# A change to a kernel

A Trainium2 kernel in raw Bass. Each change is traced through the code before it is run; then its result is given, and at the end why.

## The inputs

From the reference program:

~~~python
D_MODEL = 1024
BATCH = 1
SEQ = 128
DEPTH = 2
DEC_BATCH = 1
DEC_SEQ = 512
PAST_LEN = 128
GRID_W = 64
HEAD_DIM = 64
N_BRANCH = 4
BRANCH_DIM = D_MODEL // N_BRANCH
NA_HEADS = BRANCH_DIM // HEAD_DIM
NA_WIN_H = 8
NA_WIN_W = 16
NA_QCOLS = 16
NA_KCOLS = 32
SWA_Q_HEADS = BRANCH_DIM // HEAD_DIM
SWA_KV_HEADS = 2
SWA_WINDOW = 128
SWA_BLOCK = 128
FNET_GROUPS = 4
FNET_GROUP_DIM = BRANCH_DIM // FNET_GROUPS
DIFF_HEADS = 4
DIFF_V_DIM = BRANCH_DIM // DIFF_HEADS
DIFF_QK_DIM = DIFF_V_DIM // 2
D_FF = ((-(-8 * D_MODEL // 3)) + 255) // 256 * 256
Q_BLOCK = 128
ROPE_BASE = 10000.0
NORM_EPS = 1e-6
NEG_INF = -1e30
NA_W = NA_HEADS * HEAD_DIM
SWA_QW = SWA_Q_HEADS * HEAD_DIM
SWA_KW = SWA_KV_HEADS * HEAD_DIM
FNET_W = FNET_GROUPS * FNET_GROUP_DIM
DIFF_QKW = DIFF_HEADS * 2 * DIFF_QK_DIM
DIFF_VW = DIFF_HEADS * DIFF_V_DIM
SPLIT_SIZES = (NA_W, NA_W, NA_W, SWA_QW, SWA_KW, SWA_KW, FNET_W, DIFF_QKW, DIFF_QKW, DIFF_VW)
kernel_name = "hybrid_flow_prefix_step"
~~~

The reference program's inputs, by name, type and shape:

~~~text
x_prompt: float32 [1, 128, 1024]
x_sample: float32 [1, 512, 1024]
cache_na_kv: float32 [1, 2, 2, 128, 4, 64]
cache_swa_kv: float32 [1, 2, 2, 128, 2, 64]
cache_diff_kv: float32 [1, 2, 2, 128, 4, 64]
c: float32 [1, 1024]
c_ctx: float32 [1024]
norm1_g: float32 [2, 1024]
norm2_g: float32 [2, 1024]
ada_w: float32 [2, 1024, 6144]
ada_b: float32 [2, 6144]
w_in: float32 [2, 1024, 2304]
na_rpb: float32 [2, 4, 15, 31]
swa_sink: float32 [2, 4]
diff_lambda: float32 [2, 4, 32]
diff_subln_g: float32 [2, 64]
w_branch: float32 [2, 4, 256, 1024]
w_gate: float32 [2, 1024, 4096]
b_gate: float32 [2, 4096]
w_o: float32 [2, 1024, 1024]
w_ffn_in: float32 [2, 1024, 5632]
w_ffn_out: float32 [2, 2816, 1024]
final_norm_g: float32 [1024]
~~~

## The kernel

This version passes the check below. Parts that the changes do not touch are left out, as marked.

~~~python
from contextlib import ExitStack
import math
import numpy as np
import concourse.bass as bass
from concourse import mybir
F32 = mybir.dt.float32
F32R = mybir.dt.float32r
ALU = mybir.AluOpType
ACT = mybir.ActivationFunctionType
AX = mybir.AxisListType
P = 128
DM = 1024
KD = DM // P
NCTX, NLAT = 128, 512
T = NCTX + NLAT
TH = T // 2
TILES = T // P
L = 2
DFF = 2816
HD = 64
GRID_W = 64
PAST = 128
KEYS = NLAT + PAST
# ... lines 24 to 27 left out
NA_Q, SWA_Q, DIFF_Q, NA_K, DIFF_K, SWA_K = 0, 2, 4, 6, 8, 10
IN_A, IN_B = 10, 8
QK = IN_A + 1
V_NA, V_SWA, V_DIFF = 0, 256, 384
NBR = 4
# ... lines 33 to 41 left out
W_IN, GATE, W_O, FF_A, OUT_A, FF_B, OUT_B = range(7)
# ... lines 43 to 50 left out
PAIRS = [("na", t, c) for t in (None, 0, 1, 2, 3) for c in range(2)] + \
        [("swa", t, c) for t in (None, 0, 1, 2, 3) for c in range(2)] + \
        [("df", t, h) for t in (None, 0, 1, 2, 3) for h in range(4)]
NP = len(PAIRS)
F_OF = [sum(1 if k == "df" else 2 for k, _, _ in PAIRS[:p]) for p in range(NP + 1)]
NF = F_OF[NP]
BRANCH_ORDER = (2, 0, 1, 3)
STEPS = KD + 2
TURN_NA, TURN_SWA, TURN_DF = 11, 21, NP
def step_order():
    first = NBR * KD - KD
    jobs = [[(n, k) for k in range(STEPS)] for n in range(N_GATE)]
    order = [step for n in range(first) for step in jobs[n]]
    order += jobs[first][:KD] + jobs[first + 1][:KD] + jobs[first][KD:] + jobs[first + 1][KD:]
    return order + [step for n in range(first + 2, N_GATE) for step in jobs[n]]
def fill_plan():
    order, at, fill = step_order(), 0, {}
# ... lines 68 to 74 left out
    for p in range(1, NP):
        kind, t, _ = PAIRS[p]
        take(p, "a", 1)
        if p in (TURN_NA, TURN_SWA):
            take(p, "x", 2)
        take(p, "b", 1)
        take(p, "z", 2 if t is None else {"na": 4, "swa": 3, "df": 5}[kind])
    left = order.index((N_GATE - KD, KD)) - at
    take(NP, "a", 1)
    take(NP, "z", left - 1 - KD)
    take(NP, "x", KD)
    take(NP + 1, "a", len(order) - at)
# ... lines 87 to 99 left out
def span_of(kind, t):
    if t is None:
        return 0, 0
    if kind != "swa":
        return 0, 4
    lo, hi = max(0, t - 1), min(3, t + 1)
    return lo, hi - lo + 1
V_N1, V_N2, V_ADAB, V_BG, V_SINK, V_SUBG, V_LAM, V_LI, NV = 0, 8, 16, 64, 96, 100, 101, 229, 231
C_ID, C_ONE, C_RS, C_RD, C_CB, C_SB, C_C1, C_S1, NCC = [i * P for i in range(9)]
def build(nc, xT, ada, adb, win, wgu, wo, wff, wfa, wfb, vec, cond, fgv, cst, rope, dft, bias, ckT, cvt,
          yT, okT, ovt):
    with ExitStack() as ctx:
        def sem(name):
            return ctx.enter_context(nc.semaphore(name))
        def at(off, name, shape, dt=F32):
            return nc.alloc_sbuf_tensor_at(name, shape, dt, offset=off)
        where = 16512
        def room(size):
            nonlocal where
            where += -(-size // 32) * 32
            return where - -(-size // 32) * 32
        TB = 4 * T
        a_, b_, c_, e_, d_ = room(QK * TB), room(2 * KD * TB), room(TILES * 640 * 4), room(8 * TB), room(KD * TB)
        pts_, ck_ = room(2 * TB), room(5 * PAST * 4)
        prob_, sp_, cv_, bt_ = room(2 * (KEYS + 1) * 4), room(2 * (KEYS + 1) * 4), room(640 * 4), room(2 * KEYS * 4)
        x = at(a_, "x", [P, KD, T])
        sqacc = at(a_ + (KD + 1) * TB, "sqacc", [P, T])
        qk = at(a_, "qk", [P, QK, T])
        H = at(b_, "H", [P, 2, KD, T], F32R)
        adae = at(b_, "adae", [P, 2 * AG_E, 4, KD * P])
        V = at(c_, "V", [P, TILES, 640])
        G = at(c_, "G", [P, 2, FA, T], F32R)
        BR = at(e_, "BR", [P, 2, 4, T], F32R)
        dfs = at(e_, "dfs", [P, 4, 2 * NLAT])
        mg = at(d_, "mg", [P, KD, T])
        xn = mg
        ft, ftp = at(d_, "ft", [P, 2, 2, NLAT]), at(d_ + 16 * NLAT, "ftp", [P, 2, 2, NCTX])
        fs = at(d_, "fs", [P, 2, NS])
        rp = [at(e_ + 2 * TB, "rp0", [P, 2, NLAT]), at(e_ + 6 * TB, "rp1", [P, 2, NLAT])]
        pts, ck = at(pts_, "pts", [P, 2, KEYS]), at(ck_, "ck", [P, 5, PAST])
        prob, sp = at(prob_, "prob", [P, 2, KEYS + 1]), at(sp_, "sp", [P, 2, KEYS + 1])
        cv, bt = at(cv_, "cv", [P, 640]), at(bt_, "bt", [P, 2, KEYS])
        sm = at(prob_, "sm", [P, 4, KD * P])
# ... lines 143 to 148 stand in the diff
        wst = at(room(2 * FA * P * 4), "wst", [P, 2, FA * P])
        wr = at(room(4 * FA * P * 4), "wr", [P, 2, 2, FA * P], F32R)
        con = at(room(NCC * 4), "con", [P, NCC])
        cds = at(room(KD * 32 * 4), "cds", [P, KD, 32])
        vc = at(room(NV * 4), "vc", [P, NV])
        cd = at(room(KD * 2 * 4), "cd", [P, KD, 2])
        fg = at(room(KD * 4), "fg", [P, KD])
        mod = at(room(48 * 2 * 4), "mod", [P, 48, 2])
        am = at(room(2 * KD * 2 * 4), "am", [P, 2, KD, 2])
        st = at(room(96 * 4), "st", [P, 96])
        assert where <= 229344, where
        nm, rs, rv = st[:, 0:4], st[:, 4:8], st[:, 64:72]
# ... lines 161 to 164 left out
        xs = nc.dram_tensor("xs", (P, KD, T), F32, kind="Internal").ap()
        lp = [ctx.enter_context(nc.psum_tensor(f"lp{i}", [P, 2, 512], F32)) for i in range(2)]
        ss = [ctx.enter_context(nc.psum_tensor(f"ss{i}", [P, 2, 512], F32)) for i in range(2)]
        sflat = [t[:, :, :].rearrange("p a b -> p (a b)") for t in ss]
# ... lines 169 to 178 left out
        ld_ck, ld_cv = sem("ld_ck"), sem("ld_cv")
# ... lines 180 to 183 left out
        lin = [sem(f"lin{i}") for i in range(2)]
# ... lines 185 to 187 left out
        br_hi, br_lo = sem("br_hi"), sem("br_lo")
# ... lines 189 to 194 left out
        a_own, v_own = sem("a_own"), sem("v_own")
        sq = sem("sq")
        sqs = sem("sqs")
        nsum = sem("nsum")
        nrt = sem("nrt")
        inverse = sem("inverse")
        nbc = sem("nbc")
        cond_ready = sem("cond_ready")
        mods, mod_out = sem("mods"), sem("mod_out")
        mods_half, ld_c2 = sem("mods_half"), sem("ld_c2")
        HK = KD // 2
# ... lines 206 to 211 stand in the diff
        bt_done = sem("bt_done")
        fin = sem("fin")
        SPLITS = (KD, KD, KD, FA, FB)
        SP0 = [sum(SPLITS[:i]) for i in range(6)]
        PER_SPL = SP0[5]
        PER_VF = 1 + KD
        S_H1, S_MG, S_H2, S_GA, S_GB = range(5)
        HI0, PER_HI = {S_MG: 0, S_GA: KD, S_GB: KD + FA}, KD + FA + FB
        PER_BR = 2 * NBR
        N_DF = sum(1 for k, _, _ in PAIRS if k == "df")
        def gate0(l):
            return 1 + l * PER_DR + D0[GATE]
        NHALF = KEYS // 2
        FOUR_AT = 12
        def four_rows(p):
            kind, t, _ = PAIRS[p]
            return kind == "df" and t is not None
# ... lines 229 to 234 stand in the diff
            last = SLOTS[stage] // 2 - 1
            if not isinstance(j, int) or j < last:
                return l, stage, j + 1, s
            return (l, stage + 1, 0, s) if stage < OUT_B else (l + 1, W_IN, 0, s) if l + 1 < L else None
        WARM = 22, 5
        ident, ones = con[:, C_ID:C_ID + P], con[:, C_ONE:C_ONE + P]
        class Own:
            def __init__(self, eng, s):
                self.eng, self.s, self.n = eng, s, 0
# ... lines 244 to 248 left out
            def step(self, ins):
                self.mark(ins)
                self.wait()
        M_BR = 2
        def merged(i, k):
            return BR[:, i, k, :] if k < M_BR else H[:, i, k, :]
# ... lines 255 to 263 left out
        TURNS = [(c, C_RS) for c in (SWA_Q, SWA_Q + 1, SWA_K)] + [(c, C_RD) for c in (DIFF_Q, DIFF_Q + 1, DIFF_K, DIFF_K + 1)]
        block = ctx.enter_context(nc.Block())
        @block.sync
        def _(sy):
            for started in (*w_lo, *lin, *drained):
# ... lines 269 to 283 left out
            def pair_bias(l, p):
                kind, t, c = PAIRS[p]
                if kind == "na" and t is not None:
                    for u in range(2):
                        if p > 2:
                            sy.wait_ge(s_pre, 2 * (l * NP + p - 1) + u + 1)
                        sy.dma_start(bt[:, u, :], bias[l, t, 2 * c + u]).then_inc(ld_b[u], 16)
                elif kind == "swa" and t is not None and c == 0:
                    lo, n = span_of(kind, t)
                    before = (9, 9, 13, 15)[t]
                    sy.wait_ge(s_pre, 2 * (l * NP + before) + 2)
                    sy.dma_start(bt[:, t % 2, NLAT - n * P:NLAT], bias[l, t, 4, :, lo * P:(lo + n) * P]).then_inc(ld_b[t % 2], 16)
                    sy.dma_start(bt[:, t % 2, NLAT:KEYS], bias[l, t, 4, :, NLAT:KEYS]).then_inc(ld_b[t % 2], 16)
# ... lines 297 to 307 left out
            for l in range(L):
                for c in range(2, IN_A + IN_B):
# ... lines 310 to 314 left out
                    if c == 6:
                        sy.wait_ge(lin[0], 1 + l * PER_DR + 1)
# ... lines 317 to 321 left out
                sy.dma_start(cv[:], cvt[l]).then_inc(ld_cv, 16)
# ... lines 323 to 326 left out
                for s in range(2):
                    sy.wait_ge(drained[s], gate0(l))
# ... lines 329 to 331 left out
                sy.dma_start(ovt[l], V[:, 0, :]).then_inc(st_k, 16)
                ahead = 2
                for p in range(NP + 1):
                    if p >= 2 and p + 1 < NP:
                        pair_bias(l, p + 1)
                    if p == FOUR_AT:
                        sy.wait_ge(s_ready, 2 * (l * NP + 10))
                        sy.wait_ge(st_k, 16 * 6 * (l + 1))
                        sy.wait_ge(roped, (l + 1) * len(TURNS))
                        for c in range(2):
                            for to, at_ in ((0, HD), (HD, 0)):
                                a, b = slice(to, to + HD), slice(at_, at_ + HD)
                                sy.dma_start(qk[a, NA_Q + c, NCTX:T], qk[b, DIFF_Q + c, NCTX:T]).then_inc(ld_s, 16)
                                sy.dma_start(qk[a, NA_K + c, 0:NLAT - NHALF], qk[b, DIFF_K + c, NCTX + NHALF:T]).then_inc(ld_s, 16)
                                sy.dma_start(qk[a, NA_K + c, NLAT - NHALF:NHALF], ckT[l, b, 3 + c, :]).then_inc(ld_s, 16)
# ... lines 347 to 349 left out
                sy.wait_ge(s_ready, 2 * NP * (l + 1))
# ... lines 351 to 359 left out
                sy.wait_ge(lin[1], gate0(l) + N_GATE)
# ... lines 361 to 381 left out
                for stage, src in ((OUT_A, wfa), (FF_B, wff), (OUT_B, wfb)):
                    j0 = 0
                    if stage == OUT_B and l + 1 < L:
# ... lines 385 to 387 left out
                        sy.wait_ge(lin[1], 1 + l * PER_DR + D0[OUT_B])
# ... lines 389 to 413 left out
        def _(pe):
            def product(out, w, act, k, first, last):
                for i, (wi, ai) in enumerate(((0, 0), (0, 1), (1, 0))):
                    for h in range(2):
                        mm = pe.matmul(out[:, h, 0:TH], w[wi], act[:, ai, k, h * TH:(h + 1) * TH],
# ... lines 419 to 422 left out
            def chunk(l, stage, j, s, act, kk, ready=None, halfway=None):
                pe.wait_ge(drained[s], 1 + l * PER_DR + D0[stage] + j)
                for n, k in enumerate(kk):
# ... lines 426 to 429 left out
                    mm = product(lp[s], weight_unit(s, n), BR if stage == W_O and k < M_BR else act, k, n == 0, n == len(kk) - 1)
                mm.then_inc(lin[s], 1)
# ... lines 432 to 435 left out
            def first_pair(l, stage, ready, behind_tile={}):
# ... lines 437 to 440 left out
                for k, s in [(k, s) for k in range(both) for s in range(2)] + [(k, s) for s in range(2) for k in range(both, KD)]:
                    if s == 0:
                        pe.wait_ge(split, l * PER_SPL + SP0[ready] + k + 1)
                    mm = product(lp[s], weight_unit(s, k), H, k, k == 0, k == KD - 1)
                    if k == KD - 1:
                        mm.then_inc(lin[s], 1)
# ... lines 447 to 450 left out
            def fill(l, p, place):
                for n, k in FILL.get((p, place), ()):
                    s = n % 2
                    if k < KD:
                        if k == 0:
                            weights(l, GATE, n // 2, s)
                            pe.wait_ge(drained[0], gate0(l) + n)
                        mm = product(lp[0], weight_unit(s, k), H, k, k == 0, k == KD - 1)
                        if k == KD - 1:
                            mm.then_inc(lin[0], 1)
                    else:
                        if k == KD:
                            pe.wait_ge(drained[1], gate0(l) + n)
                            pe.wait_ge(br_lo, l * PER_BR + 2 * (n // KD) + 2)
                        mm = product(lp[1], weight_unit(s, k), BR, 2 * (n // KD % 2) + k - KD, k == KD, k == STEPS - 1)
                        if k == STEPS - 1:
                            mm.then_inc(lin[1], 1)
            def modulate(rows, units, q):
                for k in range(4):
                    for j in range(4):
                        mm = pe.matmul(rows[32 * j:32 * j + 32, 0, 0:GQ], cds[:, 4 * q + k, :], units[k][:, j * GQ:(j + 1) * GQ],
                                       start=(q == 0 and k == 0), stop=(q == 1 and k == 3))
                mm.then_inc(ada_round, 1)
            def turn_group(n, col):
                pe.wait_ge(grow_out, n)
                for h in range(2):
                    mm = pe.transpose(sflat[1][:, col + h * P:col + h * P + P], grow[:, h * P:h * P + P], ident)
                mm.then_inc(group_turned, 1)
            def norm_sum(n):
# ... lines 480 to 484 left out
                for t in range(TILES):
                    mm = pe.matmul(ss[0][:, 0, t:t + 1], tmp[:, 3, t * P:(t + 1) * P], ones[:, 0:1], start=False,
                                   stop=(t == TILES - 1))
                mm.then_inc(nsum, 1)
            def norm_spread(n):
                pe.wait_ge(inverse, n + 1)
                for t in range(TILES):
                    mm = pe.transpose(sflat[0][:, t * P:(t + 1) * P], rt[:, t:t + 1].to_broadcast([P, P]), ident)
                mm.then_inc(nbc, 1)
            def unit(p, u):
                kind, t, c = PAIRS[p]
                if kind == "na":
                    return NA_Q + c, NA_K + c, 64 * u, 64, c
                if kind == "swa":
                    return SWA_Q + c, SWA_K, 64 * u, 64, 2
                return DIFF_Q + c // 2, DIFF_K + c // 2, (c % 2) * 64 + 32 * u, 32, 3 + c // 2
            def scores(l, p):
# ... lines 502 to 504 left out
                else:
                    pe.wait_ge(pt_out, l * NF + F_OF[p])
                if 1 <= p <= len(TURNS):
                    pe.wait_ge(rot_read, l * len(TURNS) + p)
                if p == TURN_NA - 1:
                    pe.wait_ge(roped, (l + 1) * len(TURNS))
                if p == 2:
                    pe.wait_ge(ld_ck, 16 * (l + 1))
                lo, n = span_of(kind, t)
                q0 = 0 if t is None else NCTX + t * P
                if four_rows(p):
                    pe.wait_ge(ld_s, 16 * 12 * (l + 1))
                    for u in range(2):
                        qc, kc, r, m, _ = unit(p, u)
                        pe.matmul(sflat[u][:, NLAT - NHALF:NLAT], qk[r:r + m, qc, q0:q0 + P],
                                  qk[r:r + m, kc, NCTX:NCTX + NHALF], start=True, stop=True)
                    pe.wait_ge(o_out, l * NF + F_OF[p])
                    for u in range(2):
                        _, _, r, m, _ = unit(p, u)
                        r = (r + HD) % P
                        pe.matmul(sflat[u][:, NLAT:NLAT + NHALF], qk[r:r + m, NA_Q + c // 2, q0:q0 + P],
                                  qk[r:r + m, NA_K + c // 2, 0:NHALF], start=True, stop=True).then_inc(s_ready, 1)
                    return
                if n:
                    for u in range(2):
                        qc, kc, r, m, _ = unit(p, u)
                        pe.matmul(sflat[u][:, NLAT - n * P:NLAT], qk[r:r + m, qc, q0:q0 + P],
                                  qk[r:r + m, kc, NCTX + lo * P:NCTX + (lo + n) * P], start=True, stop=True)
                if p:
                    pe.wait_ge(o_out, l * NF + F_OF[p])
                for u in range(2):
                    qc, kc, r, m, cc = unit(p, u)
                    pe.matmul(sflat[u][:, NLAT:KEYS], qk[r:r + m, qc, q0:q0 + P],
                              qk[r:r + m, kc, 0:NCTX] if t is None else ck[r:r + m, cc, :], start=True, stop=True)\
                        .then_inc(s_ready, 1)
            def turn_probs(l, p):
                kind, t, c = PAIRS[p]
                _, n = span_of(kind, t)
                for u in range(F_OF[p + 1] - F_OF[p]):
                    if kind == "df":
                        pe.wait_ge(s_comb, combs(l, p))
                    else:
# ... lines 547 to 556 stand in the diff
                    if l * NF + f >= 2:
                        pe.wait_ge(o_out, l * NF + f - 1)
                    if t is not None:
                        pe.wait_ge(ld_cv, 16 * (l + 1))
                    v0 = {"na": V_NA + (2 * c + u) * HD, "swa": V_SWA + u * HD, "df": V_DIFF + c * HD}[kind]
                    for j in range(4 - n, 5):
                        val = V[:, 0, v0:v0 + HD] if t is None else \
                            cv[:, v0:v0 + HD] if j == 4 else V[:, 1 + lo + j - (4 - n), v0:v0 + HD]
                        mm = pe.matmul(sflat[f % 2][:, KEYS:KEYS + HD], pts[:, f % 2, j * P:(j + 1) * P], val,
                                       start=(j == 4 - n), stop=(j == 4))
                    mm.then_inc(pv_done, 1)
            def turn_branch(l, p):
                for c in range(2):
                    for t in range(TILES):
                        mm = pe.transpose(sflat[c][:, t * P:(t + 1) * P], otm[:, t, c * P:(c + 1) * P], ident)
                    mm.then_inc(bt_done, 1)
# ... lines 573 to 579 left out
            for l in range(L):
# ... lines 581 to 601 left out
                for c in range(IN_A + IN_B):
# ... lines 603 to 612 left out
                    elif c > 1:
                        weights(l, W_IN, c // 2, s)
                        chunk(l, W_IN, c // 2, s, H, range(KD), halfway=turn_late if g is not None else None)
                    if c > IN_A:
# ... lines 617 to 621 left out
                        for t in range(TILES):
                            mm = pe.transpose(sflat[1][:, t * P:(t + 1) * P], tmp[:, 2 + b, t * P:(t + 1) * P], ident)
                        mm.then_inc(turned, 1)
# ... lines 625 to 630 left out
                for c in range(2):
                    pe.wait_ge(v_out, l * NV_TM + NV_TM - 1 + c)
                    for kc in range(4):
                        for i in range(2):
                            pe.matmul(ss[c][:, i, 0:NS], FU[:, 1 + kc, c * P:(c + 1) * P],
                                      dfs[:, kc, i * NLAT:i * NLAT + NS], start=(kc == 0), stop=(kc == 3))
                    for i in range(2):
                        mm = pe.matmul(ss[c][:, i, NLAT - P:NLAT], FU[:, 0, c * P:(c + 1) * P],
                                       con[:, C_C1 + i * P:C_C1 + (i + 1) * P], start=True, stop=True)
                    mm.then_inc(f1, 1)
                for s in range(2):
                    pe.wait_ge(drained[s], gate0(l))
# ... lines 643 to 648 left out
                for c in range(2):
                    for i in range(2):
                        mm = pe.matmul(ss[0][:, c, NLAT - P:NLAT], con[:, C_CB + i * P:C_CB + (i + 1) * P], ftp[:, c, i, :],
                                       start=(i == 0), stop=(i == 1))
                mm.then_inc(f3, 1)
                for p in range(NP + 1):
                    if p:
                        turn_probs(l, p - 1)
                    fill(l, p, "a")
                    if 1 <= p <= len(TURNS):
                        pe.wait_ge(pt_out, l * NF + F_OF[p - 1] + 1)
                        n = p - 1
# ... lines 661 to 670 stand in the diff
                    if p < NP:
                        scores(l, p)
                    fill(l, p, "z")
                pe.wait_ge(sub_d, l + 1)
                turn_branch(l, NP)
                fill(l, NP, "x")
                fill(l, NP + 1, "a")
                for s in range(2):
                    weights(l, W_O, 0, s)
# ... lines 680 to 737 left out
        def _(act):
            own = Own(act, a_own)
# ... lines 740 to 742 left out
            def weight_hi(at):
                if at is None:
# ... lines 745 to 749 left out
                if stage == GATE and j:
                    act.wait_ge(lin[1], gate0(l) + 2 * j + s - 1)
                elif stage == W_O and isinstance(j, int) and j == 0:
                    act.wait_ge(lin[1], gate0(l) + N_GATE - 1 + s)
                else:
                    act.wait_ge(lin[s], 1 + l * PER_DR + D0[stage] + j)
                act.activation(wr[:, s, 0, 0:w], wst[:, s, 0:w], ACT.Copy).then_inc(w_hi[s], 1)
# ... lines 757 to 759 left out
            def normed_hi(n, shift, kk=range(KD)):
                for k in kk:
                    act.wait_ge(norm_x, n * KD + k + 1)
                    act.activation(H[:, 0, k, 0:NCTX], xn[:, k, 0:NCTX], ACT.Identity, bias=mod[:, shift + k, 0:1])
                    act.activation(H[:, 0, k, NCTX:T], xn[:, k, NCTX:T], ACT.Identity, bias=mod[:, shift + k, 1:2])\
                        .then_inc(h_hi, 1)
            def gate_tanh(l, jobs):
                for n in jobs:
                    act.wait_ge(lin[0], gate0(l) + n + 1)
                    act.wait_ge(drained[1], gate0(l) + n - 1)
                    i = V_BG + job(n)[2]
                    act.activation(halves(tmp[:, 2 + n % 2, :]), lp[0][:, :, 0:TH], ACT.Tanh,
                                   bias=vc[:, i:i + 1], scale=0.5).then_inc(drained[0], 1)
            def exps(l, p):
                kind, t, c = PAIRS[p]
                _, n = span_of(kind, t)
                lo = NLAT - n * P
                for u in range(2):
                    g = 2 * (l * NP + p) + u
                    act.wait_ge(s_pre, g + 1)
                    if p:
                        act.wait_ge(t_done, l * NF + min(F_OF[p - 1] + u + 1, F_OF[p]))
                    q = g % 4
                    if kind == "swa":
                        src, hi = sp[:, u, lo:KEYS + 1], KEYS + 1
                    elif kind == "na" and n:
                        src, hi = sp[:, u, lo:KEYS], KEYS
                    else:
                        at_ = first_score(p)
                        src, hi = sflat[u][:, at_:at_ + KEYS - lo], KEYS
                    act.activation(prob[:, u, lo:hi], src, ACT.Exp, bias=nm[:, q:q + 1],
                                   scale=SC_DIFF if kind == "df" else 1.0, accum_out=rs[:, q:q + 1]).then_inc(s_exp, 1)
            def probs_out(l, p):
                kind, t, c = PAIRS[p]
                lo = NLAT - span_of(kind, t)[1] * P
                for u in range(F_OF[p + 1] - F_OF[p]):
                    f = F_OF[p] + u
                    act.wait_ge(t_done, l * NF + f + 1)
                    if l * NF + f >= 2:
                        act.wait_ge(pv_done, l * NF + f - 1)
# ... lines 800 to 807 stand in the diff
            act.activation(cds[:, :, 0:2], tmp[:, 2, 0:2 * KD].rearrange("p (k c) -> p k c", c=2), ACT.Copy)\
                .then_inc(cond_wide, 1)
            act.wait_ge(cond_wide, 1)
            def root_table():
                act.activation(st[:, 84:85], epst, ACT.Sqrt)
            root_table()
            act.wait_ge(ld_x, 16)
            for k in range(KD):
                if k >= 2:
                    act.wait_ge(sqs, k - 1)
                act.activation(tmp[:, 2 + k % 2, :], x[:, k, :], ACT.Square).then_inc(sq, 1)
            def grow_copy(rows, n):
# ... lines 820 to 822 left out
                act.activation(grow[:], rows[:, 0, 0:GQ], ACT.Copy).then_inc(grow_out, 1)
            for l in range(L):
# ... lines 825 to 843 left out
                for c in range(IN_A + IN_B):
                    s = c % 2
                    act.wait_ge(lin[s], 1 + l * PER_DR + c // 2 + 1)
                    if c < IN_A or c == IN_A + NV_TM:
                        to = qk[:, c if c < IN_A else SWA_K, :]
                    else:
                        to = tmp[:, 2 + s, :]
                        if l * NV_TM + c - IN_A - 1 > 0:
                            act.wait_ge(turned, l * NV_TM + c - IN_A - 1)
                    act.activation(halves(to), lp[s][:, :, 0:TH], ACT.Copy, scale=SC_HEAD if c < DIFF_Q else 1.0)\
# ... lines 854 to 860 left out
                own.step(act.activation(bg, bg, ACT.Copy, scale=0.5))
                act.wait_ge(f1, 2 * l + 1)
                act.activation(ft[:, 0, :, 0:NS], ss[0][:, :, 0:NS], ACT.Copy)
                act.activation(ftp[:, 0, :, :], ss[0][:, :, NLAT - P:NLAT], ACT.Copy).then_inc(f2, 1)
                act.wait_ge(f3, l + 1)
                for c in range(2):
                    act.activation(fs[:, c, :], ss[1][:, c, 0:NS], ACT.Copy, scale=(NLAT * HD) ** -0.5).then_inc(f_sin, 1)
                for c in range(2):
                    act.wait_ge(f4, 2 * l + c + 1)
                    act.activation(BR[:, 0, c, :], tmp[:, c, :], ACT.Copy).then_inc(br_hi, 1)
                for p in range(NP + 1):
                    if p:
# ... lines 873 to 879 stand in the diff
                        for place in "axb":
                            jobs_hi(l, ups_in(p, place))
# ... lines 882 to 887 stand in the diff
                branch_hi(l, 3, vc[:, V_SUBG:V_SUBG + 1])
                gate_tanh(l, gates_in(NP, "x"))
                def merged_hi(kk):
                    for k in kk:
                        act.wait_ge(v_f, l * PER_VF + 1 + k + 1)
                        act.activation(merged(0, k), mg[:, k, :], ACT.Copy, scale=0.5).then_inc(a_hi, 1)
                for n, k in FILL[NP + 1, "a"]:
                    if k == KD - 1:
                        gate_tanh(l, [n])
# ... lines 897 to 903 left out
                def squares(stage, j, n):
                    for s in range(2):
                        act.wait_ge(drained[s], 1 + l * PER_DR + D0[stage] + j + 1)
                        act.wait_ge(sqs, n * SQS + 2 * j + s - 1)
                        act.activation(tmp[:, 2 + s, :], x[:, 2 * j + s, :], ACT.Square).then_inc(sq, 1)
# ... lines 909 to 917 left out
                for ff, out, n, f0, sg in ((FF_A, OUT_A, FA, 0, S_GA), (FF_B, OUT_B, FB, FA, S_GB)):
                    def hidden(i, s):
                        act.wait_ge(lin[0], 1 + l * PER_DR + D0[ff] + i + 1)
                        act.activation(halves(tmp[:, 2 + s, :]), lp[0][:, :, 0:TH], ACT.Silu).then_inc(drained[0], 1)
# ... lines 922 to 924 left out
                        act.activation(G[:, 0, i, :] if isinstance(i, int) else G[:, 0, bass.ds(i, 1), :]
                                       .rearrange("p a t -> p (a t)"), tmp[:, s, :], ACT.Copy).then_inc(a_hi, 1)
# ... lines 927 to 951 left out
        def _(ve):
            own = Own(ve, v_own)
# ... lines 954 to 957 left out
            def sum_square(n, k, k2):
                ve.wait_ge(sq, n * SQ + k + 1)
                ve.tensor_tensor(sqacc[:], sqacc[:], tmp[:, 2 + k2, :], ALU.add).then_inc(sqs, 1)
                ve.wait_ge(sqs, n * SQS + k + 1)
            def normed(n, which, shift, k0=0, k1=KD, behind_first=None):
                def over_rms(k):
                    for a, b, c in ((0, NCTX, 0), (NCTX, T, 1)):
                        m = ve.scalar_tensor_tensor(out=xn[:, k, a:b], in0=x[:, k, a:b], scalar=am[:, which, k, c:c + 1],
                                                    in1=sflat[0][:, a:b], op0=ALU.mult, op1=ALU.mult)
# ... lines 967 to 982 left out
            def weight_lo(at):
# ... lines 984 to 989 left out
                ve.tensor_tensor(wr[:, s, 1, 0:w], wst[:, s, 0:w], wr[:, s, 0, 0:w].bitcast(F32), ALU.subtract).then_inc(w_lo[s], 1)
# ... lines 991 to 999 left out
            def residual(l, stage, j, s, gate):
                ve.wait_ge(lin[s], 1 + l * PER_DR + D0[stage] + j + 1)
                k = 2 * j + s
                for a, b, c in ((0, NCTX, 0), (NCTX, TH, 1), (TH, T, 1)):
                    h = a // TH
                    m = ve.scalar_tensor_tensor(out=x[:, k, a:b], in0=lp[s][:, h, a - h * TH:b - h * TH],
                                                scalar=mod[:, gate + 2 * j + s, c:c + 1], in1=x[:, k, a:b],
                                                op0=ALU.mult, op1=ALU.add)
# ... lines 1008 to 1010 left out
            def turned_rows(col):
                return sflat[1][:, col:col + GQ].rearrange("p (h j r) -> p j h r", h=2, j=4)
            def modulation(first, n, turned_groups, col, read=None):
# ... lines 1014 to 1019 left out
                if read is None:
                    own.step(m)
                else:
                    m.then_inc(read, 1)
            def merge(l, jobs):
                for n in jobs:
                    b, kd, _ = job(n)
                    ve.wait_ge(lin[1], gate0(l) + n + 1)
                    ve.wait_ge(drained[0], gate0(l) + n + 1)
                    gate, up = halves(tmp[:, 2 + n % 2, :]), lp[1][:, :, 0:TH]
                    first, last = n < KD, n >= (NBR - 1) * KD
                    if not first:
                        own.wait()
                    if last and kd:
                        ve.wait_ge(v_f, l * PER_VF + 1 + kd)
                    ve.scalar_tensor_tensor(out=halves(mg[:, kd, :] if first else tmp[:, 1, :]), in0=gate, scalar=1.0, in1=up,
                                            op0=ALU.add, op1=ALU.mult).then_inc(drained[1], 1)
                    if not first:
                        ve.wait_ge(drained[1], gate0(l) + n + 1)
                        m = ve.tensor_tensor(mg[:, kd, :], mg[:, kd, :], tmp[:, 1, :], ALU.add)
                        if last:
                            m.then_inc(v_f, 1)
                        else:
                            own.mark(m)
            def maxima(l, p):
                kind, t, c = PAIRS[p]
                _, n = span_of(kind, t)
                lo = NLAT - n * P
                for u in range(2):
                    g = 2 * (l * NP + p) + u
                    mx = nm[:, g % 4:g % 4 + 1]
                    S, sink = sflat[u], vc[:, V_SINK + c + 2 * u:V_SINK + c + 2 * u + 1] if kind == "swa" else None
                    ve.wait_ge(s_ready, g + 1)
                    if kind == "swa" or (kind == "na" and n):
                        if g >= 2:
                            ve.wait_ge(s_exp, g - 1)
                    if kind == "swa":
                        ve.tensor_copy(sp[:, u, KEYS:KEYS + 1], sink)
                    if kind == "swa" and not n:
                        own.step(ve.tensor_copy(sp[:, u, lo:KEYS], S[:, lo:KEYS]))
                        ve.tensor_reduce(mx, sp[:, u, lo:KEYS + 1], AX.X, ALU.max, negate=True).then_inc(s_pre, 1)
                    elif kind == "swa" or (kind == "na" and n):
                        if kind == "na":
# ... lines 1063 to 1067 left out
                        own.step(ve.tensor_tensor_reduce(
                            out=sp[:, u, lo:KEYS], in0=S[:, lo:KEYS], in1=bt[:, slot, lo:KEYS], scale=1.0,
                            scalar=sink if kind == "swa" else LOWEST, op0=ALU.add, op1=ALU.max, accum_out=mx))
                        ve.tensor_scalar(mx, mx, -1.0, None, ALU.mult).then_inc(s_pre, 1)
                    else:
                        at_ = first_score(p)
                        own.step(ve.tensor_reduce(mx, S[:, at_:at_ + KEYS - lo], AX.X, ALU.max))
                        ve.tensor_scalar(mx, mx, -(1.0 if kind == "na" else SC_DIFF), None, ALU.mult).then_inc(s_pre, 1)
            def rotate(l, n):
                ve.wait_ge(rot, l * len(TURNS) + n + 1)
                ve.tensor_tensor(tmp[:, 0, 0:NLAT], ss[0][:, 0, :], rp[n >= 3][:, 1, :], ALU.mult).then_inc(rot_read, 1)
            def rotated(l, n):
                c = TURNS[n][0]
                ve.wait_ge(rot_read, l * len(TURNS) + n + 1)
                own.step(ve.tensor_tensor(tmp[:, 1, 0:NLAT], qk[:, c, NCTX:T], rp[n >= 3][:, 0, :], ALU.mult))
                ve.tensor_tensor(qk[:, c, NCTX:T], tmp[:, 0, 0:NLAT], tmp[:, 1, 0:NLAT], ALU.add).then_inc(roped, 1)
                ve.wait_ge(roped, l * len(TURNS) + n + 1)
            def sums(l, p):
                kind, t, c = PAIRS[p]
                lo = NLAT - span_of(kind, t)[1] * P
                g = 2 * (l * NP + p)
# ... lines 1089 to 1095 stand in the diff
                                            in1=prob[:, 0, lo:KEYS], op0=ALU.mult, op1=ALU.add).then_inc(s_comb, 1)
# ... lines 1097 to 1105 stand in the diff
                    ve.wait_ge(pv_done, l * NF + f + 1)
                    ve.tensor_scalar(to, sflat[f % 2][:, KEYS:KEYS + HD], rv[:, q8:q8 + 1], None, ALU.mult).then_inc(o_out, 1)
                    if kind == "df":
                        i = tile * 4 + h
                        ve.wait_ge(o_out, l * NF + f + 1)
                        m = ve.tensor_tensor_reduce(out=tmp[:, 0, 0:HD], in0=to, in1=to, scale=1.0, scalar=0.0,
                                                    op0=ALU.mult, op1=ALU.add, accum_out=ssq[:, i:i + 1])
                        if f == NF - 1:
                            m.then_inc(sub_a, 1)
                        else:
                            own.step(m)
            def branch_lo(l, i, gain=None):
                for c in range(2):
# ... lines 1119 to 1125 stand in the diff
                    m.then_inc(br_lo, 1)
            def early_half(half):
                ve.wait_ge(group_turned, half + 1)
                k0 = HK * half
                for part in range(2):
                    for c in range(2):
                        to = KD * part + k0
                        m = ve.tensor_tensor(channels(mod[:, to:to + HK, c]),
                                             turned_rows(MODS_EARLY + half * GQ)[:, 2 * part:2 * part + 2, :, c],
                                             channels(vc[:, V_ADAB + to:V_ADAB + to + HK]), ALU.add)
                own.step(m)
                for c in range(2):
                    m = ve.scalar_tensor_tensor(out=am[:, 0, k0:k0 + HK, c], in0=mod[:, KD + k0:KD + k0 + HK, c], scalar=1.0,
                                                in1=vc[:, V_N1 + k0:V_N1 + k0 + HK], op0=ALU.add, op1=ALU.mult)
# ... lines 1140 to 1147 left out
            own.step(ve.memset(sqacc[:], 0.0))
# ... lines 1149 to 1151 left out
            for l in range(L):
# ... lines 1153 to 1164 left out
                for c in range(IN_A + IN_B):
                    g = turn_at(l, c)
                    if g is not None:
# ... lines 1168 to 1171 left out
                    if c > IN_A:
                        j = c - 1 - IN_A
                        ve.wait_ge(turned, l * NV_TM + j + 1)
                        to = V[:, :, j * P:(j + 1) * P] if j < 5 else FU[:, :, (j - 5) * P:(j - 4) * P]
                        ve.tensor_copy(to, sflat[1][:, 0:T].rearrange("p (t c) -> p t c", t=TILES)).then_inc(v_out, 1)
                    weight_lo(behind(l, W_IN, c // 2, c % 2))
                for i in range(2):
                    lv = vc[:, V_LAM + 64 * i:V_LAM + 64 * i + 64]
                    m = ve.tensor_tensor_reduce(out=tmp[:, i, 0:32], in0=lv[:, 0:32], in1=lv[:, 32:64], scale=1.0, scalar=0.0,
                                                op0=ALU.mult, op1=ALU.add, accum_out=lam2[:, i:i + 1])
                m.then_inc(v_f, 1)
                ve.wait_ge(a_f, l + 1)
                own.step(ve.tensor_tensor(neglam, lam2[:, 1:2], lam2[:, 0:1], ALU.subtract))
                own.step(ve.tensor_tensor(neglam, neglam, vc[:, V_LI:V_LI + 1], ALU.subtract))
                ve.wait_ge(f1, 2 * l + 2)
                ve.tensor_copy(ft[:, 1, :, 0:NS], ss[1][:, :, 0:NS])
                ve.tensor_copy(ftp[:, 1, :, :], ss[1][:, :, NLAT - P:NLAT]).then_inc(f2, 1)
                ve.wait_ge(f3, l + 1)
                for c in range(2):
                    ve.tensor_scalar(tmp[:, c, 0:NCTX], ss[0][:, c, NLAT - P:NLAT], (NCTX * HD) ** -0.5, None, ALU.mult)
                    ve.wait_ge(f_sin, 2 * l + c + 1)
                    ve.scalar_tensor_tensor(out=tmp[:, c, NCTX:NCTX + NS], in0=ss[0][:, c, 0:NS], scalar=(NLAT * HD) ** -0.5,
                                            in1=fs[:, c, :], op0=ALU.mult, op1=ALU.add)
                    ve.scalar_tensor_tensor(out=tmp[:, c, NCTX + NS:T], in0=ss[0][:, c, NS - 2:0:-1], scalar=(NLAT * HD) ** -0.5,
                                            in1=fs[:, c, NS - 2:0:-1], op0=ALU.mult, op1=ALU.subtract).then_inc(f4, 1)
                for c in range(2):
# ... lines 1198 to 1205 stand in the diff
                        rotate(l, p - 1)
                    if p:
                        outputs(l, p - 1)
                    if p < NP:
                        maxima(l, p)
                    if 1 <= p <= len(TURNS):
                        rotated(l, p - 1)
                    if p < NP:
                        sums(l, p)
# ... lines 1215 to 1220 stand in the diff
                df = otm[:, :, :].rearrange("p t (h d) -> p t h d", h=4)
                ve.tensor_tensor(df, df, srt.rearrange("p (t h o) -> p t h o", t=TILES, o=1).to_broadcast([P, TILES, 4, HD]),
                                 ALU.mult).then_inc(sub_d, 1)
                own.mark(ve.memset(sqacc[:], 0.0))
                merge(l, ups_of(NP - 1))
                branch_lo(l, 3, vc[:, V_SUBG:V_SUBG + 1])
                def merged_lo(kk):
                    for k in kk:
                        ve.wait_ge(a_hi, ah + HI0[S_MG] + k + 1)
                        ve.scalar_tensor_tensor(out=merged(1, k), in0=mg[:, k, :], scalar=0.5, in1=merged(0, k).bitcast(F32),
                                                op0=ALU.mult, op1=ALU.subtract).then_inc(split, 1)
                for n in ups_in(NP + 1, "a"):
# ... lines 1233 to 1242 left out
                def outer(stage, j, gate, n):
                    for s in range(2):
                        residual(l, stage, j, s, gate)
                        if n is not None and not (s and isinstance(j, int)):
# ... lines 1247 to 1253 left out
                own.step(ve.memset(sqacc[:], 0.0))
                for ff, out, n, f0, sg in ((FF_A, OUT_A, FA, 0, S_GA), (FF_B, OUT_B, FB, FA, S_GB)):
                    def hidden(i, s):
                        weight_lo(behind(l, ff, i, 0))
                        ve.wait_ge(lin[1], 1 + l * PER_DR + D0[ff] + i + 1)
                        ve.wait_ge(drained[0], 1 + l * PER_DR + D0[ff] + i + 1)
                        ve.tensor_tensor(halves(tmp[:, s, :]), lp[1][:, :, 0:TH], halves(tmp[:, 2 + s, :]), ALU.mult)\
# ... lines 1261 to 1266 left out
                        ve.tensor_tensor(g[1], tmp[:, s, :], g[0].bitcast(F32), ALU.subtract).then_inc(split, 1)
# ... lines 1268 to 1284 left out
            for k in range(KD):
                ve.scalar_tensor_tensor(out=x[:, k, :], in0=x[:, k, :], scalar=fg[:, k:k + 1], in1=sflat[0][:, 0:T],
                                        op0=ALU.mult, op1=ALU.mult).then_inc(fin, 1)
def constants():
# ... lines 1289 to 1292 left out
    rope = np.zeros((P, 4, NLAT), np.float32)
    rows, cols = np.arange(NLAT) // GRID_W, np.arange(NLAT) % GRID_W
    for n, (w, c0) in enumerate(((64, C_RS), (32, C_RD))):
        half, quarter = w // 2, w // 4
        inv = np.float32(10000.0) ** (-np.arange(quarter, dtype=np.float32) * np.float32(2.0) / np.float32(half))
        for p in range(P):
            d = p % w
            e = d % half
            ang = (rows if d < half else cols).astype(np.float32) * inv[e % quarter]
# ... lines 1302 to 1315 left out
def biases(rpb):
    tok = np.arange(NLAT)
# ... lines 1318 to 1335 left out
    I = {k: np.asarray(v) for k, v in inputs.items()}
# ... lines 1337 to 1378 left out
        args.append(nc.dram_tensor(n, shape, F32, kind="ExternalOutput").ap())
# ... lines 1380 to 1388 left out
~~~

## The check

Each version is built for the chip and then run in the instruction-level simulator with its race detector on. The run must end, and the outputs must be finite and agree with the reference within bounds. A version can fail by a data race, a semaphore race, a deadlock, NaN or inf, wrong values, a read of memory that it has not written, or a refusal by the build. The simulator fills memory that was never written with NaN and refuses most reads of bytes that still belong to an earlier tile.

## Change 1, to the kernel above

~~~diff
--- before.py
+++ after.py
@@ -143,6 +143,8 @@
         smc, smc3, smh = at(c_, "smc", [P, 3, KD * P]), at(pts_, "smc3", [P, 1, KD * P]), at(b_, "smh", [P, 4, KD * P])
         o_ = room(TILES * 256 * 4)
         otm, FU = at(o_, "otm", [P, TILES, 256]), at(o_, "FU", [P, TILES, 256])
+        ofm = at(o_, "ofm", [P, 2, T])
+        wide = at(room(P * 4), "wide", [P, P])
         GQ = KD * P // 4
         grow = at(room(GQ * 4), "grow", [P, GQ])
         tmp = at(room(4 * TB), "tmp", [P, 4, T])
@@ -206,6 +208,7 @@
         turned, v_out = sem("turned"), sem("v_out")
         f1, f2, f3, f4, f_sin = [sem(n) for n in ("f1", "f2", "f3", "f4", "f_sin")]
         rot, rot_read, roped = sem("rot"), sem("rot_read"), sem("roped")
+        s_inv = sem("s_inv")
         s_ready, s_pre, s_exp, s_comb = sem("s_ready"), sem("s_pre"), sem("s_exp"), sem("s_comb")
         t_done, pt_out, pv_done, o_out = sem("t_done"), sem("pt_out"), sem("pv_done"), sem("o_out")
         sub_a, sub_s, sub_d = sem("sub_a"), sem("sub_s"), sem("sub_d")
@@ -229,6 +232,8 @@
         def first_score(p):
             kind, t, c = PAIRS[p]
             return NLAT - NHALF if four_rows(p) else NLAT - span_of(kind, t)[1] * P
+        def invs(l, p):
+            return l * (NP - N_DF) + p + 1
         def combs(l, p):
             return l * N_DF + p - (NP - N_DF) + 1
         def behind(l, stage, j, s):
@@ -547,10 +552,29 @@
                         pe.wait_ge(s_exp, 2 * (l * NP + p) + u + 1)
                     for j in range(4 - n, 5):
                         mm = pe.transpose(sflat[u][:, j * P:(j + 1) * P], prob[:, u, j * P:(j + 1) * P], ident)
+                    if kind != "df" and not u:
+                        pe.wait_ge(s_inv, invs(l, p))
+                        mm = pe.transpose(sflat[0][:, KEYS:KEYS + P], wide[:], ident)
                     mm.then_inc(t_done, 1)
             def values(l, p):
                 kind, t, c = PAIRS[p]
                 lo, n = span_of(kind, t)
+                if kind != "df":
+                    f = l * NF + F_OF[p]
+                    pe.wait_ge(pt_out, f + 2)
+                    if f:
+                        pe.wait_ge(o_out, f)
+                    if t is not None:
+                        pe.wait_ge(ld_cv, 16 * (l + 1))
+                    for j in range(4 - n, 5):
+                        for u in range(2):
+                            v0 = V_NA + (2 * c + u) * HD if kind == "na" else V_SWA + u * HD
+                            val = V[:, 0, v0:v0 + HD] if t is None else \
+                                cv[:, v0:v0 + HD] if j == 4 else V[:, 1 + lo + j - (4 - n), v0:v0 + HD]
+                            mm = pe.matmul(sflat[1][HD * u:HD * u + HD, KEYS:KEYS + P], val, pts[:, u, j * P:(j + 1) * P],
+                                           start=(j == 4 - n), stop=(j == 4))
+                    mm.then_inc(pv_done, 2)
+                    return
                 for u in range(F_OF[p + 1] - F_OF[p]):
                     f = F_OF[p] + u
                     pe.wait_ge(pt_out, l * NF + f + 1)
@@ -661,10 +685,7 @@
                         pe.matmul(ss[0][:, 0, :], con[:, TURNS[n][1]:TURNS[n][1] + P], qk[:, TURNS[n][0], NCTX:T],
                                   start=True, stop=True).then_inc(rot, 1)
                     if p in (TURN_NA, TURN_SWA):
-                        pe.wait_ge(pt_out, l * NF + F_OF[p])
-                        turn_branch(l, p)
                         fill(l, p, "x")
-                        pe.wait_ge(br_lo, l * PER_BR + (4 if p == TURN_NA else 6))
                     if p:
                         values(l, p - 1)
                     fill(l, p, "b")
@@ -800,8 +821,15 @@
                     act.activation(pts[:, f % 2, lo:KEYS], sflat[u][:, lo:KEYS], ACT.Copy).then_inc(pt_out, 1)
             def branch_hi(l, i, gain=1.0):
                 for c in range(2):
-                    act.wait_ge(bt_done, l * 6 + 2 * (i - 1) + c + 1)
+                    act.wait_ge(bt_done, 2 * l + c + 1)
                     act.activation(BR[:, 0, 2 * (i % 2) + c, :], sflat[c][:, 0:T], ACT.Copy, scale=gain).then_inc(br_hi, 1)
+            def heads_hi(l, i):
+                act.wait_ge(roped, (l + 1) * len(TURNS))
+                if i == 2:
+                    act.wait_ge(lin[1], gate0(l) + KD)
+                act.wait_ge(o_out, l * NF + 20 * i)
+                for c in range(2):
+                    act.activation(BR[:, 0, 2 * (i % 2) + c, :], ofm[:, c, :], ACT.Copy).then_inc(br_hi, 1)
             act.wait_ge(ld_cd, 16)
             own.step(act.activation(tmp[:, 2, 0:2 * KD], cd[:, :, :].rearrange("p k c -> p (k c)"), ACT.Silu))
             act.wait_ge(cond_ready, 1)
@@ -873,7 +901,6 @@
                         probs_out(l, p - 1)
                     gate_tanh(l, gates_in(p, "a"))
                     if p in (TURN_NA, TURN_SWA):
-                        branch_hi(l, 1 if p == TURN_NA else 2)
                         gate_tanh(l, gates_in(p, "x"))
                     gate_tanh(l, gates_in(p, "b"))
                     if p < NP:
@@ -882,6 +909,8 @@
                         exps(l, p)
                         gate_tanh(l, gates_in(p, "z"))
                         jobs_hi(l, ups_in(p, "z"))
+                        if p + 1 in (TURN_NA, TURN_SWA):
+                            heads_hi(l, 1 if p + 1 == TURN_NA else 2)
                 act.wait_ge(sub_a, l + 1)
                 act.activation(srt, ssq, ACT.Sqrt, bias=epst, scale=1.0 / HD).then_inc(sub_s, 1)
                 gate_tanh(l, gates_in(NP, "z"))
@@ -1089,7 +1118,9 @@
                 q, q8 = g % 4, g % 8
                 ve.wait_ge(s_exp, g + 2)
                 own.step(ve.reciprocal(rv[:, q8:q8 + 2], rs[:, q:q + 2]))
-                if kind == "df":
+                if kind != "df":
+                    ve.tensor_copy(wide[:].rearrange("p (u d) -> p u d", u=2),
+                                   rv[:, q8:q8 + 2].rearrange("p (u o) -> p u o", o=1).to_broadcast([P, 2, HD])).then_inc(s_inv, 1)
                     own.step(ve.scalar_tensor_tensor(out=c1[:, 0:1], in0=rs[:, q:q + 1], scalar=neglam,
                                                      in1=rv[:, q8 + 1:q8 + 2], op0=ALU.mult, op1=ALU.mult))
                     ve.scalar_tensor_tensor(out=prob[:, 0, lo:KEYS], in0=prob[:, 1, lo:KEYS], scalar=c1[:, 0:1],
@@ -1097,9 +1128,24 @@
             def outputs(l, p):
                 kind, t, c = PAIRS[p]
                 g = 2 * (l * NP + p)
+                tok = slice(0, P) if t is None else slice((1 + t) * P, (2 + t) * P)
+                out, inv = sflat[1][:, KEYS:KEYS + P], tmp[:, 0, NLAT:NLAT + P]
+                if kind != "df":
+                    ve.wait_ge(pt_out, l * NF + F_OF[p] + 1)
+                    own.step(ve.tensor_copy(inv, sflat[0][:, KEYS:KEYS + P]))
+                if kind == "na":
+                    ve.wait_ge(pv_done, l * NF + F_OF[p] + 2)
+                    ve.tensor_tensor(ofm[:, c, tok], out, inv, ALU.mult).then_inc(o_out, 2)
+                    return
+                if kind == "swa":
+                    ve.wait_ge(pv_done, l * NF + F_OF[p] + 2)
+                    for u in range(2):
+                        a, b = slice(HD * c, HD * c + HD), slice(HD * u, HD * u + HD)
+                        ve.tensor_tensor(ofm[a, u, tok], out[b, :], inv[b, :], ALU.mult).then_inc(o_out, 1)
+                    return
                 for u in range(F_OF[p + 1] - F_OF[p]):
                     f = F_OF[p] + u
-                    h = {"na": 2 * c + u, "swa": c + 2 * u, "df": c}[kind]
+                    h = c
                     tile = 0 if t is None else 1 + t
                     to = otm[:, tile, h * HD:(h + 1) * HD]
                     q8 = (g + u) % 8
@@ -1119,7 +1165,7 @@
                     ve.wait_ge(br_hi, l * PER_BR + 2 * i + c + 1)
                     hi, lo = BR[:, 0, 2 * (i % 2) + c, :].bitcast(F32), BR[:, 1, 2 * (i % 2) + c, :]
                     if gain is None:
-                        m = ve.tensor_tensor(lo, sflat[c][:, 0:T], hi, ALU.subtract)
+                        m = ve.tensor_tensor(lo, ofm[:, c, :], hi, ALU.subtract)
                     else:
                         m = ve.scalar_tensor_tensor(out=lo, in0=sflat[c][:, 0:T], scalar=gain, in1=hi,
                                                     op0=ALU.mult, op1=ALU.subtract)
@@ -1198,8 +1244,6 @@
                     ve.wait_ge(br_hi, l * PER_BR + c + 1)
                     ve.tensor_tensor(BR[:, 1, c, :], tmp[:, c, :], BR[:, 0, c, :].bitcast(F32), ALU.subtract).then_inc(br_lo, 1)
                 for p in range(NP + 1):
-                    if p in (TURN_NA, TURN_SWA):
-                        branch_lo(l, 1 if p == TURN_NA else 2)
                     if 1 <= p <= len(TURNS):
                         if p == 1:
                             ve.wait_ge(ld_r, 32 * (l + 1))
@@ -1215,6 +1259,9 @@
                         if p < NP - 1:
                             merge(l, ups_of(p))
                         jobs_lo(l, ups_of(p))
+                        if p + 1 in (TURN_NA, TURN_SWA):
+                            branch_lo(l, 1 if p + 1 == TURN_NA else 2)
+                            ve.wait_ge(br_lo, l * PER_BR + (4 if p + 1 == TURN_NA else 6))
                 ve.wait_ge(sub_s, l + 1)
                 own.step(ve.reciprocal(ssq, srt))
                 own.step(ve.tensor_scalar(srt, ssq, vc[:, V_LI + 1:V_LI + 2], None, ALU.mult))
~~~

### Trace

1. The hunks in order.
   - Allocation: `ofm` is [P,2,T] at `o_`, sharing bytes with `otm` and `FU`. `wide` adds 512 B.
   - New semaphore `s_inv`, with helper `invs`.
   - `turn_probs`: an extra transpose of `wide` into `sflat[0][:, 640:768]` for non-df, u = 0.
   - `values`: the non-df form writes `sflat[1]` rows 64u, columns 640:768, with `pv_done` +2.
   - PE turn points: `turn_branch`, a `pt_out` wait and a `br_lo` wait are removed.
   - ACT: `bt_done` count changed, `heads_hi` added, `branch_hi` moved out of the turns.
   - `sums`: `if kind == "df":` becomes `if kind != "df":`, followed by a copy into `wide`.
   - `outputs`: na and swa write `ofm`.
   - `branch_lo`: reads `ofm` when gain is None; its call moves to the end of iterations 10 and 20, with a `br_lo` wait.

2. Space. T = 640, TB = 2560. `G` at `c_` spans 5120·FA bytes. FA's definition is not printed, but FA = 12 makes `G` end exactly where `ck` ends (12800+20480+20480+5120+2560 = 61440). With it:
   - 16512+122880+7680+17984 = 165056
   - +5120+512+1024+10240 = 181952
   - +12288+24576 = 218816
   - +4096+1024+928+64+32+384+128+384 = 225856, below 229344.

   Both views at `o_` are 5120 B, so the overlay fits.

3. Overlay lifetimes. Is `FU` still being read when `ofm` is first written? DVE waits `f1` ≥ 2l+2 before the pair loop, after every `FU` matmul. `otm` is first written by `outputs(l, 20)` in DVE iteration 21. `ofm` is last read at the end of iteration 20, by ACT (DVE waits `br_hi`) and by DVE (`ve.wait_ge(br_lo, … 6)`). Closed.

4. `BR` reuse. `BR[:,0,2:4]` starts at e_+5120, where `rp0` lies; `heads_hi` waits for all 7 `roped`. For i = 2 it overwrites branch 0's tiles. `act.wait_ge(lin[1], gate0(l) + KD)` is met once up products 0..7 finish. Those are 80 steps, and the fill counts give 4+48+4+6+40 = 102 steps for p = 1 to 19. PE thus gets there without needing `heads_hi`. PE's readers still wait on `br_lo` at k == KD, so for `BR` the removed PE wait is covered.

5. Counts. F_OF[10] = 20 and F_OF[20] = 40, so `o_out` ≥ 20·i fits, with outputs 9 and 19 issued in iterations 10 and 20. `bt_done` rises by 2 per layer, matching `2 * l + c + 1`. `pv_done` and `o_out` each gain 2 per na or swa pair, which keeps NF = 60. The Trainium skill lists compute semaphores as incrementing by 1; here a matmul and a vector op add 2. No printed line shows that this is refused, so some doubt is left.

6. New PSUM use. In `values`, lhsT is `val` [128 keys, 64] and rhs is `pts` [128, 128], giving [64,128] at partition 64u. Is one group's start harmful to the other? On trn2 the Trainium skill's PSUM page gives the zero region as bank × written quadrants: u = 0 takes quadrants 0 and 1, u = 1 takes 2 and 3. The groups are independent. Before scores write bank 1 again, `pe.wait_ge(o_out, l * NF + F_OF[p])` covers DVE's reads of both `sflat[0][:, 640:768]` and `sflat[1]`. DVE reads `sflat[0]` bank 1 after `pt_out` F+1, so ACT's u = 0 read is past.

7. `wide`. `sums(l,p)` writes it; the previous transpose of it incremented `t_done`, which precedes the `pt_out` that `outputs(l,p-1)` waited for. The PE read waits `s_inv` ≥ p+1. If every non-df pair increments once, `invs` = l·20+p+1 is right. Closed for `wide` itself.

8. The rest of `sums`. After the diff the block is:
   - `if kind != "df":`
   - `ve.tensor_copy(wide…).then_inc(s_inv, 1)`
   - `own.step(ve.scalar_tensor_tensor(out=c1[:, 0:1], …))`
   - `ve.scalar_tensor_tensor(out=prob[:, 0, lo:KEYS], …).then_inc(s_comb, 1)`

   Is an `else` or a second `if kind == "df"` hidden? The hunk header says 7 lines become 9. Six context lines and three added lines make 9, so nothing is missing. The context lines keep their indentation and now sit under `kind != "df"`. The printed continuation `in1=prob[:, 0, lo:KEYS] … s_comb` ends `sums`. The differential combine therefore runs for na and swa pairs and never for df pairs.

9. Pair 0, layer 0, by hand. ACT's exps raise `s_exp` to 1 and 2, writing `prob[:,0,512:641-1]` and `prob[:,1,…]`. DVE waits `s_exp` ≥ 2, computes reciprocals, copies `wide` (`s_inv` = 1), computes `c1`, then writes `prob[:, 0, 512:640]`. PE in `turn_probs(0)`, u = 0, waits only `s_exp` ≥ 1 and transposes `prob[:, 0, 512:640]`. Its `s_inv` wait stands after those reads, and `s_inv` is raised before DVE's write, so it orders nothing about them. No semaphore puts PE's read before DVE's write or behind it: `s_comb` is awaited only for df. This is an unordered read and write of the same SBUF bytes, already at the first pair and in every na and swa pair.

10. Does it deadlock instead? Non-df pairs raise `s_comb` 20 times per layer. `combs` asks for 1..20 in layer 0 and 21..40 in layer 1. The 20 increments match N_DF = 20, so the df waits are met early. At p = 20, PE waits `s_comb` ≥ 1, true since pair 0, so its transpose of `prob[:,0]` is not ordered after ACT's exp either. That is a second race. The df branch also lacks its lambda combine and its normalization, so its values would be wrong.

11. The swa outputs move partitions (`ofm[a, u, tok]` from `out[b, :]`) with starts of 0 or 64; `out` and `inv` both start at the same b, one in PSUM and one in SBUF. Output head 2u+c lands at chunk u, row 64c, matching the old h = c + 2u.

12. Weighing. The space, overlays, counts and PSUM groups hold. The combine left under `kind != "df"` gives an unordered DVE write against PE's transpose read of `prob[:, 0]` at pair 0, on every schedule. Wrong values follow from the same line but would be met only at the comparison. No hang comes from it, because the `s_comb` totals coincide. The expected first failure is a data race on `prob`.

Verdict before the run: it fails with a data race (chance of passing: 3 in 100).

### Result

The version failed with a data race.

~~~text
RaceCondition: Single-core race (core 0)
WRITE(prob_66) without proper synchronization with prior op READ(prob_66) which is PE instruction #1202, but this WRITE is only synchronized with PE instructions through #1189.
Prior Instruction I-2177 :  PE Matmult wait:S[s_exp]>=1 out=[dt.float32@ss0_set+512:[[1024, 128], [1, 128]]] in=[dt.float32@con_82_set:[[1024, 128], [1, 128]], dt.float32@prob_66_set+512:[[1282, 128], [1, 128]]] start_tensor_calc=True stop_tensor_calc=True is_transpose=True tile_size=(128, 128) tile_position=(0, 0) 
Current Instruction I-14893 : DVE TensorScalarPtr wait:S[v_own]>=9 out=[dt.float32@prob_66_set+512:[[1282, 128], [1, 128]]] in=[dt.float32@prob_66_set+1153:[[1282, 128], [1, 128]], dt.float32@st_89_set+16:[[96, 128], [1, 1]], dt.float32@prob_66_set+512:[[1282, 128], [1, 128]]] op0=AluOpType.mult reverse0=False op1=AluOpType.add reverse1=False apply_transpose=False is_tensor_scalar_addr=False is_scalar_tensor_tensor=True is_tensor_tensor_scan=False negate_second_output=False  update:S[s_comb]++1
~~~

## Trying a fix

Steps 8 and 9 found this fault: READ I-2177 (PE #1202) is pair 0's `prob` transpose, and WRITE I-14893, updating `s_comb`, is the combine placed under `kind != "df"`; its ordering reaches only PE #1189. The repair must supply an `else:` that returns the combine to df pairs.

~~~diff
--- before.py
+++ after.py
@@ -1122,4 +1122,5 @@
                     ve.tensor_copy(wide[:].rearrange("p (u d) -> p u d", u=2),
                                    rv[:, q8:q8 + 2].rearrange("p (u o) -> p u o", o=1).to_broadcast([P, 2, HD])).then_inc(s_inv, 1)
+                else:
                     own.step(ve.scalar_tensor_tensor(out=c1[:, 0:1], in0=rs[:, q:q + 1], scalar=neglam,
                                                      in1=rv[:, q8 + 1:q8 + 2], op0=ALU.mult, op1=ALU.mult))
~~~

With `else:`, na and swa pairs only fill `wide` and raise `s_inv`, 20 times per layer as `invs` expects; df pairs alone write `prob[:, 0]` and raise `s_comb`, which PE awaits before its transpose. No space or count changes. The remaining risk is a fault the early stop hid: the two interleaved groups in `sflat[1]`, the increments of 2, or the `BR` handover in `heads_hi`. These all trace as ordered, so a pass is likely. Chance of passing: 85 in 100.

The patched version passed the check.

The run confirms the cause: with the combine back under df, the check passes; the patched version was not run on a chip. The patch cures the fault, adds no wait and keeps every part of the change. No run tested the remaining hunks alone. The forecast's "df pairs alone write `prob[:, 0]`" is false: ACT's `exps` writes it for each kind; only DVE's combine is df's alone.

## Why change 1 failed

The deciding rule comes from the message: a write must be synchronized with the earlier read of the same bytes by another engine.

In the first kernel the combine ran only for df, where PE waits for `s_comb` before transposing, so the write came first and the read after it.

A chip would be harmed too (not run). The engines are unsynchronized, and unsynced access to one memory is a real hazard by the Trainium skill's "Trainium Architecture — The Big Picture". Whatever the timing, df pairs lose their second map.

The trace in hindsight. The forecast before the first run was right, and steps 8 and 9 decided it.

Step 10, "and its normalization", is false: the `rv` reciprocals still run for every kind, and `outputs` still multiplies df by `rv[:, q8:q8 + 1]`; only the combine with the second map is missing. The second race it names, at p = 20, was not reported by a run; in the patched version its cause is gone, since df pairs raise `s_comb` again.

The pass settles step 5's doubt for this check only: increments of 2 on `pv_done` and `o_out` are accepted. Step 2 guessed FA = 12 from the layout, and step 4's counts rest partly on left-out lines.

To carry over. When a branch condition is inverted to insert code, list the unchanged lines still indented under it, and check for each kind whether those lines should run, and whether a semaphore orders their accesses before or after every conflicting access to the same buffer by another engine.
